# Pooling mixer and three-dilation attention step over prompt and sample tokens

A Trainium2 kernel in Tile, and a series of changes to it. Each change is traced through the code, then its result is given.

The kernel normalises the prompt in four quarters of 512 tokens, with eight sample tokens riding on the first, and runs a pooling mixer, then dilated attention in three groups, then an output projection and final norm. Every large product splits its operands into a rounded high part and a remainder, and `dense` accumulates three of the cross terms in one PSUM bank. Work is a list of units whose generators yield between batches of matmuls; `tick` counts down deferred functions and advances side generators such as the attention pipeline. Intermediate tensors go through DRAM tiles such as `h1d`, `qkd` and `vd`. Tile places the semaphores from the reads and writes in the order in which the code emits them, and a tile's slot passes on only when its readers are done.

## The inputs

The reference program's inputs, by name, type and shape:

~~~text
x_prompt: float32 [1, 2048, 1024]
x_sample: float32 [8, 1, 1024]
state_pool: float32 [1, 8, 15, 1024]
cache_kv_w128: float32 [8, 128, 2, 16, 64]
cache_kv_w512: float32 [8, 512, 2, 16, 64]
cache_kv_w2048: float32 [8, 512, 2, 16, 64]
g_a: float32 [1, 1024]
w_a_in: float32 [1, 1024, 2048]
w_a_group: float32 [1, 4, 256, 256]
a_scale: float32 [1, 1024]
w_a_out: float32 [1, 1024, 1024]
g_kv: float32 [1024]
w_kv: float32 [1024, 6144]
g_b: float32 [1, 1024]
w_b_in: float32 [1, 1024, 4096]
w_b_out: float32 [1, 1024, 1024]
g_final: float32 [1024]
~~~

## The kernel

This version passes the check below. Parts that the changes do not touch are left out, as marked.

~~~python
import math
from contextlib import ExitStack
import numpy as np
import concourse.bacc as bacc
import concourse.bass as bass
import concourse.tile as tile
from concourse import mybir
from concourse.bass_utils import run_bass_kernel_spmd
from concourse._compat import with_exitstack
F32 = mybir.dt.float32
F32R = mybir.dt.float32r
AF = mybir.ActivationFunctionType
OP = mybir.AluOpType
AX = mybir.AxisListType
P = 128
D = 1024
KT = D // P
SEQ = 2048
NB = 8
HALF = 1024
TOT = SEQ + NB
NQ = 4
QN = SEQ // NQ
WINDOWS = (2, 4, 8, 16)
NSTATE = 15
NPAIR = 8
DIL = (1, 4, 16)
NCACHE = (128, 128, 32)
NKEY = sum(NCACHE)
NEW0 = NKEY
NSC = NKEY + 3
EPS = 1e-6
QSCALE = 0.125
BIG = 3.0e38
Q0_CHUNKS = ((0, 256), (256, 520))
Q_CHUNKS = ((0, 512),)
C_CHUNKS = tuple((max(0, 296 * i - 8), min(296 * i + 288, TOT)) for i in range(7))
CM = 296
ATTN_RATE = 0.9
SA_LAST = 0.8
WB_RATE = 0.7
def half_col(hf):
    return 0 if hf == 0 else HALF + NB
@with_exitstack
def step_kernel(ctx: ExitStack, tc: tile.TileContext, a: dict):
    nc = tc.nc
    vec, act, pool, pe = nc.vector, nc.scalar, nc.gpsimd, nc.tensor
    load_dma = store_dma = nc.sync.dma_start
    const = ctx.enter_context(tc.tile_pool(name="const", bufs=1))
    dram = ctx.enter_context(tc.tile_pool(name="dram", bufs=1, space=bass.MemoryType.DRAM))
    psum = ctx.enter_context(tc.tile_pool(name="psum", bufs=2, space=bass.MemoryType.PSUM))
    def ps_tile(tag, name):
        return psum.tile([P, 512], F32, tag=tag, name=name)
    G_A, G_KV, G_B, A_SC, G_F = range(5)
    gvec = const.tile([P, 5, KT], F32, name="gvec")
    load_dma(gvec, a["gvec"])
    gq = const.tile([P, KT], F32, name="gq")
    vec.tensor_scalar(gq, gvec[:, G_B], -QSCALE, None, op0=OP.mult)
    ones = const.tile([P, P], F32, name="ones")
    vec.memset(ones, 1.0)
    ident = const.tile([P, P], F32, name="ident")
    h1d = [dram.tile([P, TOT], F32, name=f"h1d{k}") for k in range(KT)]
    sgd = [dram.tile([P, TOT], F32, name=f"sgd{k}") for k in range(NPAIR)]
    yd = [dram.tile([P, TOT], F32, name=f"yd{k}") for k in range(NPAIR)]
    qkd = [[[dram.tile([2, 64, 2, SEQ], F32, name=f"{'qk'[kind]}d{g}_{p}") for p in range(NPAIR)]
            for g in range(3)] for kind in range(2)]
    vd = [[dram.tile([SEQ, P], F32, name=f"vd{g}_{p}") for p in range(NPAIR)] for g in range(3)]
    wp = ctx.enter_context(tc.tile_pool(name="wp", bufs=2))
    big_ctx = ctx.enter_context(ExitStack())
    big_x = big_ctx.enter_context(tc.tile_pool(name="bigx", bufs=1))
    low_ctx = ctx.enter_context(ExitStack())
    rpool = low_ctx.enter_context(tc.tile_pool(name="rpool", bufs=1))
    big_y = low_ctx.enter_context(tc.tile_pool(name="bigy", bufs=1))
    smp = rpool.tile([P, NPAIR, 3, 3, NB], F32, name="smp")
    sgs = rpool.tile([P, NPAIR, NB], F32, name="sgs")
    rstd2 = {}
    hn2 = {}
    N = type("N", (), {})()
# ... lines 79 to 89 left out
    def q_pair(pl, i, name):
        if pl is big_y and i == 1:
            return tuple(Two([pl.tile([P, KH2, QN], F32R, tag=f"{x}1{j}", name=f"{name}{x}{j}") for j in range(2)])
                         for x in "hl")
        return tuple(pl.tile([P, KT, QN + NB], F32R, tag=f"{x}{i}", name=f"{name}{x}") for x in "hl")
    def w_dma(src, buf):
        st = (wp, N.w1)[buf].tile([P, KT, P], F32, tag=f"wst{buf}", name="wst", bufs=1)
        load_dma(st, src)
        return st
    def w_scale(st, gs):
        pool.tensor_tensor(st, st, gs[:, :, None].to_broadcast([P, KT, P]), OP.mult)
    def w_split(st, eng, out):
# ... lines 102 to 104 left out
    ring = [wp.tile([P, 4, KH2, P], F32R, name=f"ring{x}", bufs=1) for x in "hl"]
# ... lines 106 to 113 left out
    class Unit:
        pair = False
        def __init__(self, src, gs, eng, run):
            self.src, self.gs, self.eng, self.go = src, gs, eng, run
        def load(self):
            self.st = w_dma(self.src, self.buf)
        def scale(self):
            if self.gs is not None:
                w_scale(self.st, self.gs)
        def hi(self):
            self.w = slot2()
            act.activation(self.w[0], self.st, AF.Copy)
        def lo(self):
            for k in ((0, KT),) if self.eng is pool else ((0, KH2), (KH2, KT)):
                k = slice(*k)
                self.eng.tensor_sub(self.w[1][:, k], self.st[:, k], self.w[0][:, k].bitcast(F32))
        def run(self):
            return self.go(self.w)
    class Pair:
        pair = True
        def __init__(self, parity, src, gs, run):
            self.par, self.src, self.gs, self.go = parity, src, gs, run
            self.st, self.w = [None, None], {}
        def load(self, i):
            if self.par == 0:
                self.st[i] = w_dma(self.src[i], i)
            else:
                self.st[i] = N.praw[i]
                load_dma(self.st[i], self.src[i])
            self.a = {(i_, j): (self.st[i_][:, j * KH2:(j + 1) * KH2] if self.st[i_] is not None else None)
                      for i_ in range(2) for j in range(2)}
        def scale(self, i):
            w_scale(self.st[i], self.gs[i])
        def s1(self):
            self.t = N.bt.tile([P, KH2, P], F32, name="ws1")
# ... lines 149 to 155 left out
        def raw(self, o):
            return self.t if o == 3 else self.a[((0, 0), (0, 1), (0, 0), None, (1, 0), (0, 1), (1, 1))[o]]
        def hi(self, o):
            self.w[o] = slot()
            act.activation(self.w[o][0], self.raw(o), AF.Copy)
        def lo(self, o):
            vec.tensor_sub(self.w[o][1], self.raw(o), self.w[o][0].bitcast(F32))
        def run(self):
            return self.go(self.w)
    def q_chunks(q):
        return Q0_CHUNKS if q == 0 else Q_CHUNKS
    def dense(w, x, chunks, evac, kt=KT, ws=slice(0, P), tags=("d",)):
        (wh, wl), (xh, xl) = w, x
        for c0, c1 in chunks:
            n = c1 - c0
            ps = ps_tile(tags[N.turn % len(tags)], "psd")
            N.turn += 1
            cnt = 0
            for k in range(kt):
                for i, (u, v) in enumerate(((wh, xh), (wh, xl), (wl, xh))):
                    pe.matmul(ps[:, :n], u[:, k, ws], v[:, k, c0:c1], start=(k == 0 and i == 0),
                              stop=(k == kt - 1 and i == 2))
                    cnt += n
                    if cnt >= 4096 and not (k == kt - 1 and i == 2):
                        cnt = 0
                        yield
            evac(ps, c0, c1)
            yield
    def rstd_from(acc, rstd, n, diag):
        for _ in rstd_steps(acc, rstd, n, diag):
            pass
    def rstd_steps(acc, rstd, n, diag, wait=0):
# ... lines 188 to 190 left out
        for b in range(nb):
            o = min(b * P, n - P)
            pe.matmul(ps[:, b:b + 1], acc[:, o:o + P], ones[:, 0:1], start=True, stop=True)
        v, t, r = (const.tile([P, 8], F32, name=f"rs{x}", bufs=2)[:, :nb] for x in range(3))
        vec.tensor_scalar(v, ps[:, :nb], 1.0 / D, EPS, op0=OP.mult, op1=OP.add)
# ... lines 196 to 215 left out
    def do(fn, *args):
        items.append(lambda: fn(*args))
    def unit(src, gs, eng, run):
        items.append(Unit(src, gs, eng, run))
    def defer(ticks, fn):
        deferred.append([ticks, fn])
    def flush():
        while deferred:
            deferred.pop(0)[1]()
    def tick():
        for d in deferred:
            d[0] -= 1
        for d in [d for d in deferred if d[0] <= 0]:
            deferred.remove(d)
            d[1]()
        for sd in list(sides):
            sd[2] += sd[1]
            while sd[2] >= 1.0 and sd in sides:
                sd[2] -= 1.0
                if next(sd[0], 0) == 0:
                    sides.remove(sd)
    def side(gen, rate, name=None):
        sides.append([gen, rate, 0.0, name])
    def finish(name=None):
        for sd in list(sides):
            if name is None or sd[3] == name:
                for _ in sd[0]:
                    pass
                sides.remove(sd)
    def plan(u, nxt, nn):
        acts = {}
        def at(step, *fns):
            acts.setdefault(step, []).extend(fns)
        if u.pair:
# ... lines 250 to 261 left out
            else:
                at(1, nxt.load)
                at(3, nn.load)
                at(10, nxt.scale)
                at(12, nxt.hi)
                at(14, nxt.lo)
        elif nxt is not None and nxt.pair:
            at(0, lambda: nxt.scale(0), lambda: nxt.scale(1))
            at(3, lambda: nxt.hi(0), nxt.s1)
            at(4, lambda: nxt.lo(0))
            at(5, lambda: nxt.hi(1), nxt.s3)
            at(6, lambda: nxt.lo(1), nxt.s2)
        elif nxt is not None:
            at(0, nxt.scale)
            at(1, nxt.hi)
            at(2, nxt.lo)
            if nn is not None and nn.pair:
                at(2, lambda: nn.load(0))
                at(3, lambda: nn.load(1))
            elif nn is not None:
                at(2, nn.load)
        return acts
    def stream():
        units = [it for it in items if not callable(it)]
        for i, u in enumerate(units):
            u.buf = max(N.attn_unit + 1 - i, 0) % 2
        for u in units[:2]:
# ... lines 289 to 312 left out
    def q_len(q):
        return QN + (NB if q == 0 else 0)
    def open_a():
        N.actx = ExitStack()
        ac = N.actx.enter_context(tc.tile_pool(name="aconst", bufs=1, side="right"))
        N.work = N.actx.enter_context(tc.tile_pool(name="awork", bufs=7, side="right"))
        N.ap = N.actx.enter_context(tc.tile_pool(name="apair", bufs=1, side="right"))
        N.invc = ac.tile([P, 4, 16], F32, name="invc")
        N.state = N.nwork.tile([P, KT, NB, NSTATE], F32, tag="xk", name="state")
        N.us_o = ac.tile([P, KT, NB], F32, name="us_o")
        N.poolp_o = ac.tile([P, KT, NSTATE], F32, name="poolp_o")
        N.halo = ac.tile([P, KT, 16], F32, name="halo")
# ... lines 325 to 329 left out
    def work_tile(name, tag="w", bufs=None):
        return N.work.tile([P, 16 + QN + NB], F32, tag=tag, name=name, bufs=bufs)
# ... lines 332 to 353 left out
    def norm_sum(q):
# ... lines 355 to 357 left out
        for k in range(KT):
            xk = load_x(q, k)
            if last is not None:
                last()
            def last(k=k, xk=xk):
                if k == 0:
                    act.activation(acc[:, :n], xk[:, :n], AF.Square)
# ... lines 365 to 370 left out
    def norm_split(q):
# ... lines 372 to 376 left out
        for k in range(KT):
            xk = load_x(q, k)
            if last is not None:
                last()
            def last(k=k, xk=xk):
                vec.scalar_tensor_tensor(xk[:, :n], xk[:, :n], gvec[:, G_A, k:k + 1], rstd[:, :n],
                                         op0=OP.mult, op1=OP.mult)
# ... lines 384 to 390 left out
    A_TAGS = ("d", "s", "t")
    def prep_g(g):
        st = work_tile("gst")
        load_dma(st[:, :4 * P], a["wG"][g].rearrange("p k c -> p (k c)"))
        gh = N.ap.tile([P, 4 * P], F32R, name="gh")
        gl = N.ap.tile([P, 4 * P], F32R, name="gl")
# ... lines 397 to 401 left out
    def run_u(q, g, j):
        def run(w):
            n, ct, win = q_len(q), 2 * g + j, WINDOWS[g]
            if j == 0:
                N.R[g] = (N.ap.tile([P, 2, QN + NB], F32R, tag="rh", name="rh"),
                          N.ap.tile([P, 2, QN + NB], F32R, tag="rl", name="rl"))
            else:
                prep_g(g)
            rh, rl = N.R[g]
            ue = work_tile("ue")
            vec.tensor_copy(ue[:, 0:16], N.halo[:, ct])
            def ev(ps, c0, c1):
                if q == 0:
                    vec.tensor_tensor(ue[:, 16 + c0:16 + c1], ps[:, :c1 - c0], N.rstd[:, c0:c1], OP.mult)
                else:
                    act.activation(ue[:, 16 + c0:16 + c1], ps[:, :c1 - c0], AF.Copy)
                if c1 == n:
                    defer(1, window)
            def window():
                us = ue[:, 16 + QN:16 + QN + NB]
                if q < NQ - 1:
                    vec.tensor_copy(N.halo[:, ct], ue[:, QN:QN + 16])
                else:
                    vec.tensor_copy(N.poolp_o[:, ct], ue[:, QN + 1:QN + 16])
                cur, sh, lo = ue, 1, 0
                while sh < win:
                    nx = work_tile("sw")
                    lo += sh
                    vec.tensor_add(nx[:, lo:16 + QN], cur[:, lo:16 + QN], cur[:, lo - sh:16 + QN - sh])
                    cur, sh = nx, 2 * sh
                r = work_tile("r")
                vec.scalar_tensor_tensor(r[:, :QN], cur[:, 16:16 + QN], 1.0 / win, ue[:, 16:16 + QN],
                                         op0=OP.mult, op1=OP.subtract)
                if q == 0:
                    vec.tensor_mul(cur[:, 16:32], cur[:, 16:32], N.invc[:, g])
                    vec.tensor_sub(r[:, 0:16], cur[:, 16:32], ue[:, 16:32])
                    ss = N.ap.tile([P, NB], F32, name="ss")
                    vec.tensor_reduce(ss, N.state[:, ct, :, NSTATE - (win - 1):], AX.X, OP.add)
                    vec.tensor_add(ss, ss, us)
                    vec.scalar_tensor_tensor(r[:, QN:QN + NB], ss, 1.0 / win, us, op0=OP.mult, op1=OP.subtract)
                    vec.tensor_copy(N.us_o[:, ct], us)
                act.activation(rh[:, j, :n], r[:, :n], AF.Copy)
                pool.tensor_sub(rl[:, j, :n], r[:, :n], rh[:, j, :n].bitcast(F32))
            yield from dense(w, N.hn, q_chunks(q), ev, tags=A_TAGS)
        return run
    def group_product(q, ct):
        n = q_len(q)
        g, j = divmod(ct, 2)
        yh, yl = N.y
        y = work_tile("y")
        sg = N.SG[ct]
        def ev(ps, c0, c1):
            vec.scalar_tensor_tensor(y[:, c0:c1], ps[:, :c1 - c0], gvec[:, A_SC, ct:ct + 1],
                                     sg[:, c0:c1], op0=OP.mult, op1=OP.mult)
        for _ in dense(N.gw, N.R[g], q_chunks(q), ev, kt=2, ws=slice(j * P, j * P + P), tags=("o",)):
            pass
        act.activation(yh[:, ct, :n], y[:, :n], AF.Copy)
        vec.tensor_sub(yl[:, ct, :n], y[:, :n], yh[:, ct, :n].bitcast(F32))
    def run_g(q, ct):
        def run(w):
            sg = N.SG[ct] = work_tile("sg", "sg", 3)
            n = q_len(q)
            def ev(ps, c0, c1):
                if q == 0:
                    vec.tensor_tensor(sg[:, c0:c1], ps[:, :c1 - c0], N.rstd[:, c0:c1], OP.mult)
                    act.activation(sg[:, c0:c1], sg[:, c0:c1], AF.Silu)
                else:
                    act.activation(sg[:, c0:c1], ps[:, :c1 - c0], AF.Silu)
                if c1 == n:
                    defer(2, lambda: group_product(q, ct))
            yield from dense(w, N.hn, q_chunks(q), ev, tags=A_TAGS)
        return run
    def run_o(q, ct):
        def run(w):
            n = q_len(q)
            if ct == 0:
                N.acc2 = work_tile("acc2", "acc", 1)
            xk = load_x(q, ct)
            acc2 = N.acc2
            def ev(ps, c0, c1):
                vec.tensor_add(xk[:, c0:c1], ps[:, :c1 - c0], xk[:, c0:c1])
                if c1 < n:
                    return
                for d0, o, m in q_pieces(q):
                    store_dma(h1d[ct][:, d0:d0 + m], xk[:, o:o + m])
                if ct == 0:
                    act.activation(acc2[:, :n], xk[:, :n], AF.Square)
                else:
                    sq = work_tile("sq2")
                    act.activation(sq[:, :n], xk[:, :n], AF.Square)
                    pool.tensor_add(acc2[:, :n], acc2[:, :n], sq[:, :n])
                if ct == KT - 1:
                    r2 = rstd2[q] = rpool.tile([P, QN + NB], F32, tag="rstd2", name="rstd2", bufs=2)
                    defer(2, lambda: rstd_from(acc2, r2, n, work_tile("nv")))
            yield from dense(w, N.y, q_chunks(q), ev, tags=A_TAGS)
        return run
    def norm_b(q):
        n = q_len(q)
        hh, hl = hn2[q] = q_pair(big_y if q < 2 else big_x, q % 2, f"hn2_{q}")
        for k in range(0, KT, 2):
            xk = N.nwork.tile([P, 2, QN + NB], F32, tag="xk", name="xk2")
            for i in range(2):
                for c0, o, m in q_pieces(q):
                    load_dma(xk[:, i, o:o + m], h1d[k + i][:, c0:c0 + m])
            yield
            yield
            r2 = rstd2[q][:, None, :n].to_broadcast([P, 2, n])
            vec.tensor_tensor(xk[:, :, :n], xk[:, :, :n], r2, OP.mult)
            act.activation(hh[:, k:k + 2, :n], xk[:, :, :n], AF.Copy)
            pool.tensor_sub(hl[:, k:k + 2, :n], xk[:, :, :n], hh[:, k:k + 2, :n].bitcast(F32))
            yield
    def norm_stage():
        N.raw = {}
        for q in (2, 3):
            N.raw[q] = big_y.tile([P, KT, QN], F32, tag="hl"[q - 2] + "0", name="xraw")
# ... lines 517 to 519 left out
    def norm_late(q):
        hh, hl = hn2[q] = q_pair(big_x, q % 2, f"hn2_{q}")
        raw = N.raw[q]
        r2 = rstd2[q][:, None, :QN].to_broadcast([P, 2, QN])
        for k in range(0, KT, 2):
            vec.tensor_tensor(raw[:, k:k + 2], raw[:, k:k + 2], r2, OP.mult)
            act.activation(hh[:, k:k + 2, :QN], raw[:, k:k + 2], AF.Copy)
            pool.tensor_sub(hl[:, k:k + 2, :QN], raw[:, k:k + 2], hh[:, k:k + 2, :QN].bitcast(F32))
    def xblock(j, q):
        return [t[:, j * KH2:(j + 1) * KH2, :] for t in hn2[q]]
    def make_t():
        b11, b12, b21, b22 = (xblock(j, q) for j in range(2) for q in range(2))
        pairs = [q_pair(big_x, i, f"t{i}") for i in range(2)]
        t1, t2, t3, t4 = ([t[:, j * KH2:(j + 1) * KH2] for t in pr] for pr in pairs for j in range(2))
        N.xops = (b11, b21, t2, t1, t3, b22, t4)
        M = QN + NB
        def split(t, tmp, sl, n):
            act.activation(t[0][:, sl, :n], tmp[:, :, :n], AF.Copy)
            defer(1, lambda: pool.tensor_sub(t[1][:, sl, :n], tmp[:, :, :n], t[0][:, sl, :n].bitcast(F32)))
        for kk in range(0, KH2, 2):
            sl = slice(kk, kk + 2)
            h = lambda t, n=QN, o=0: t[0][:, sl, o:n].bitcast(F32)
            lo = lambda t, n=QN, o=0: t[1][:, sl, o:n].bitcast(F32)
            tmp = N.nwork.tile([P, 2, M], F32, tag="xk", name="tmp")
            w = tmp[:, :, :QN]
            vec.tensor_sub(w, h(b12), h(b11))
            vec.tensor_add(w, w, lo(b12))
            vec.tensor_sub(w, w, lo(b11))
            split(t1, tmp, sl, QN)
            yield
            yield
            vec.tensor_sub(w, h(b22), w)
            vec.tensor_add(w, w, lo(b22))
            vec.tensor_add(tmp[:, :, QN:], h(b11, M, QN), lo(b11, M, QN))
            split(t2, tmp, sl, M)
            yield
            yield
            vec.tensor_sub(tmp, h(b21, M), tmp)
            vec.tensor_add(tmp, tmp, lo(b21, M))
            split(t4, tmp, sl, M)
            yield
            w = tmp = N.bt.tile([P, 2, QN], F32, tag="xs", name="tmp3")
            vec.tensor_sub(w, h(b22), h(b12))
            vec.tensor_add(w, w, lo(b22))
            vec.tensor_sub(w, w, lo(b12))
            split(t3, tmp, sl, QN)
            yield
    N.nwork = low_ctx.enter_context(tc.tile_pool(name="nwork", bufs=1))
# ... lines 568 to 601 left out
    def open_b():
        N.bctx = ctx.enter_context(ExitStack())
        N.bc = N.bctx.enter_context(tc.tile_pool(name="bconst", bufs=1, side="right"))
        N.bw = N.bctx.enter_context(tc.tile_pool(name="bwork", bufs=2, side="right"))
        N.bw2 = None
        N.sctx = ctx.enter_context(ExitStack())
        N.bt = N.sctx.enter_context(tc.tile_pool(name="btmp", bufs=1, side="right"))
        N.sp = N.sctx.enter_context(tc.tile_pool(name="sample", bufs=1, side="right"))
        N.cs2 = N.bc.tile([P, HALF], F32, name="cs2")
        N.cs = N.sp.tile([80, 2], F32, name="cs")
        load_dma(N.cs, a["cs_s"])
    def half_tables(hf):
        load_dma(N.cs2, a["cs2"][:, hf * HALF:(hf + 1) * HALF])
    def dense_h(hf, w, evac):
        for qq in range(2):
            q = 2 * hf + qq
            yield from dense(w, hn2[q], q_chunks(q),
                             lambda ps, c0, c1: evac(ps, qq, qq * QN + c0, min(c1, QN) - c0, c1 > QN))
    def run_gate(hf, ct):
        def run(w):
            sg = N.bw.tile([P, HALF], F32, tag="w", name="sgb")
            def ev(ps, qq, o, m, smpl):
                act.activation(sg[:, o:o + m], ps[:, :m], AF.Silu)
                if smpl:
                    act.activation(sgs[:, ct], ps[:, m:m + NB], AF.Silu)
            yield from dense_h(hf, w, ev)
            c = half_col(hf)
            defer(1, lambda: store_dma(sgd[ct][:, c:c + HALF], sg))
        return run
    class Rope:
        def __init__(self, hf, g):
            self.hf, self.g, self.xs, self.units = hf, g, None, []
        def gather(self, kind, p, raw):
            if self.xs is None:
                self.xs = N.bc.tile([P, HALF], F32, name="xs")
            xs, u = self.xs, len(self.units)
            self.units.append((kind, p, raw))
            for b in range(2):
                x0, r0 = 32 * u + 16 * b, 64 * b
                load_dma(xs[x0:x0 + 16], raw[r0:r0 + 16])
                load_dma(xs[64 + x0:72 + x0], raw[r0 + 8:r0 + 16])
                load_dma(xs[72 + x0:80 + x0], raw[r0:r0 + 8])
            if u == 1:
                defer(3, self.turn)
# ... lines 646 to 656 left out
        def split(self, kind, p, raw):
# ... lines 658 to 665 left out
            rh = N.bw.tile([P, HALF], F32R, name="rh", bufs=1)
# ... lines 667 to 679 left out
    def run_qk(hf, kind, g, p):
        def run(w):
            raw = raw_tile()
            if kind == 1:
                N.rope = Rope(hf, g)
            rp = N.rope
            def ev(ps, qq, o, m, smpl):
                act.activation(in_order(raw, g, o, m), as_order(ps, g, m), AF.Copy)
                if smpl:
                    vec.tensor_copy(smp[:, p, kind, g], ps[:, m:m + NB])
                if o + m == HALF:
                    defer(1, lambda: rp.gather(kind, p, raw))
            yield from dense_h(hf, w, ev)
        return run
    done = {}
    N.nraw = 0
    def raw_tile():
        N.nraw += 1
        if N.nraw % 3 == 0 and N.bw2 is not None:
            return N.bw2.tile([P, HALF], F32, name="raw3")
        return N.bw.tile([P, HALF], F32, tag="w", name="raw")
    def turn_v(hf, g, p, qq, vT):
        pt = ps_tile("t" if hf else "o", "pvt")
        for b in range(4):
            pe.transpose(pt[:, b * P:(b + 1) * P], vT[:, b * P:(b + 1) * P], ident)
        t0 = hf * HALF + qq * QN
        vt = v_tile(qq)
        act.activation(vt, pt.rearrange("p (b c) -> p b c", b=4), AF.Copy)
        by_block = lambda ap: ap.rearrange("(b t) c -> t b c", t=P)
        store_dma(by_block(vd[g][p][t0:t0 + QN]), vt)
        last = t0 + QN == SEQ
        if last:
            done[p, g] = done.get((p, g), 0) + 1
        if g == 2:
            store_dma(by_block(a["o_v2"][p][t0:t0 + QN]), vt)
        elif last:
            store_dma(by_block(a[f"o_v{g}"][p]), vt[:, (3, 0)[g]:])
    def v_tile(i):
        shape = [P, 4, P]
        if N.bw2 is not None:
            return N.bw2.tile(shape, F32, name="vt", bufs=2)
        if i % 2:
            return N.nwork.tile(shape, F32, tag="xk", name="vt")
        return N.bt.tile(shape, F32, tag="xs", name="vt")
    def run_v(hf, g, p):
        def run(w):
            vT = [N.bw.tile([P, QN], F32, tag="v", name="vT", bufs=2) for _ in range(2)]
            def ev(ps, qq, o, m, smpl):
                act.activation(vT[qq][:, o - qq * QN:o - qq * QN + m], ps[:, :m], AF.Copy)
                if smpl:
                    vec.tensor_copy(smp[:, p, 2, g], ps[:, m:m + NB])
                if o + m == (qq + 1) * QN:
                    defer(2, lambda: turn_v(hf, g, p, qq, vT[qq]))
            yield from dense_h(hf, w, ev)
        return run
    def run_pair(par, kind, heads, hooks):
        def run(w):
            if par == 0:
                dst = [N.bw.tile([P, HALF], F32, tag="w", name="raw") for _ in range(2)]
# ... lines 739 to 761 left out
            def after(i):
                x = bank["x"]
                if i == 0:
                    for c in range(2):
                        copy(0, 256 * c, x[c], 256)
                    act.activation(sample(0), x[1][:, 256:256 + NB], AF.Copy)
                elif i == 1:
                    v = bank["v"]
                    for c in range(2):
                        add(0, 256 * c, v[c], 256)
                    vec.tensor_add(sample(0), sample(0), v[1][:, 256:256 + NB])
                elif i == 2:
                    for c in range(2):
                        copy(0, QN + 256 * c, x[c], 256)
                elif i == 3:
                    copy(1, QN, bank["y"][0], QN)
                elif i == 4:
                    for c in range(2):
                        add(1, QN + 256 * c, x[c], 256)
                elif i == 5:
                    add(0, QN, bank["y"][0], QN)
                    post(0)
                else:
                    for c in range(2):
                        copy(1, 256 * c, x[c], 256)
                    act.activation(sample(1), x[1][:, 256:256 + NB], AF.Copy)
                    post(1)
            for i, (b, n) in enumerate((("x", QN + NB), ("v", QN + NB), ("x", QN + NB), ("y", QN), ("x", QN),
                                        ("y", QN), ("x", QN + NB))):
                first = b not in bank
                if first:
                    bank[b] = [ps_tile({"x": "ds"[par], "v": "o", "y": "t"}[b], f"pw{b}")
                               for _ in range(1 if b == "y" else 2)]
                (wh, wl), (xh, xl) = w[i], N.xops[i]
                chunks = [(0, n)] if b == "y" else [(0, 256), (256, n)]
                for ps, (c0, c1) in zip(bank[b], chunks):
                    cnt = 0
                    for k in range(KH2):
                        for j, (u, v) in enumerate(((wh, xh), (wh, xl), (wl, xh))):
                            pe.matmul(ps[:, :c1 - c0], u[:, k], v[:, k, c0:c1], start=(first and k == 0 and j == 0),
                                      stop=(k == KH2 - 1 and j == 2), skip_group_check=True)
                            cnt += 1
                            if b == "y" and cnt == 6:
                                yield
                    if c0 == 0 and b != "y":
                        yield
                after(i)
# ... lines 809 to 811 left out
        return run
    def gate_unit(hf, ct):
        unit(a["wQ"][24 + ct], gvec[:, G_B], vec, run_gate(hf, ct))
    def source(kind, g, p):
        if kind == 0:
            return a["wQ"][g * NPAIR + p], gq
        return a["wKV"][(2 * g + kind - 1) * NPAIR + p], gvec[:, G_KV]
# ... lines 819 to 823 left out
    tokd = [dram.tile([2, 3, NB, P], F32, name=f"tokd{p}") for p in range(NPAIR)]
    pd = [dram.tile([16, NSC], F32, name=f"pd{p}") for p in range(NPAIR)]
    def sample_attn(p):
        sp = N.sp
        sm = sp.tile([80, 48], F32, name="sm")
# ... lines 829 to 841 left out
        sb = sp.tile([48, P], F32, name="sb")
# ... lines 843 to 846 left out
        for g in range(3):
            nk = NCACHE[g]
            n = nk + (3 if g == 2 else 0)
            kt_ = sp.tile([P, D], F32, tag="s4", name="skt", bufs=2)
            qb = sp.tile([P, D], F32, tag="s4", name="sqb", bufs=2)
# ... lines 852 to 861 left out
            sg_t = sp.tile([P, 16], F32, name=f"sg_t{g}")
# ... lines 863 to 870 left out
        st = sp.tile([16, 4], F32, name="sst")
        vec.tensor_reduce(st[:, 0:1], pt[:16, :NSC], AX.X, OP.min)
        prob = sp.tile([16, NSC], F32, name="prob")
# ... lines 874 to 878 left out
        ys = sp.tile([P, NB], F32, name="ys")
        for b0, b1 in ((0, 3), (3, 6), (6, 8)):
            m = b1 - b0
            vt = sp.tile([P, D], F32, tag="s4", name="svt", bufs=2)[:, :m * NSC].rearrange("p (b k) -> p b k", b=m)
            pb = sp.tile([P, D], F32, tag="s4", name="spb", bufs=2)[:, :m * NSC].rearrange("p (b k) -> p b k", b=m)
# ... lines 884 to 896 left out
    def start_attention():
# ... lines 898 to 903 left out
        N.bw2 = N.b2ctx.enter_context(tc.tile_pool(name="bwork2", bufs=1, side="right"))
# ... lines 905 to 910 left out
    def open_pairs():
        finish("mt")
        flush()
        b12 = [big_y.tile([P, KH2 * QN], F32, tag=f"{x}10", name=f"pair{x}") for x in "hl"]
# ... lines 915 to 921 left out
    for p in range(0, NPAIR, 2):
        for g in range(3):
            for kind in (1, 0, 2):
                last = p == NPAIR - 2 and g == 2 and kind == 2
                pair_unit(kind, ((g, p), (g, p + 1)),
                          {1: norm_stage, 3: lambda: norm_late(2)} if last else {})
        do(lambda p=p: side(both_samples(p), SA_LAST if p == NPAIR - 2 else 0.6, f"sa{p}"))
    do(lambda: norm_late(3))
    do(flush)
    do(half_tables, 1)
    for p in range(NPAIR):
        for g in range(3):
# ... lines 934 to 936 left out
            if p == 0 and g == 0:
                N.attn_unit = sum(not callable(it) for it in items)
                do(start_attention)
    for ct in range(NPAIR):
        gate_unit(1, ct)
    statd = [[dram.tile([4, SEQ], F32, name=f"statd{g}_{p}") for p in range(NPAIR)] for g in range(2)]
    wrow = [dram.tile([12, SEQ], F32, name=f"wrow{p}") for p in range(NPAIR)]
    def prompt_attn():
        actx = N.tctx = ctx.enter_context(ExitStack())
        mk = lambda name, bufs: actx.enter_context(tc.tile_pool(name=name, bufs=bufs))
        tcn, tl, tw, tot, tst = mk("tconst", 1), mk("tload", 2), mk("twork", 2), mk("tot", 1), mk("tst", 1)
        mask = tcn.tile([P, 2 * P], F32, name="mask")
        load_dma(mask, a["mask"])
        sel = tcn.tile([P, 3, P], F32R, name="sel")
        raw = tl.tile([P, 640], F32, tag="kt", name="raws", bufs=3)[:, :3 * P]
        load_dma(raw, a["sel"].rearrange("p g c -> p (g c)"))
        act.activation(sel, raw.rearrange("p (g c) -> p g c", g=3), AF.Copy)
        spread = [tcn.tile([P, 512], F32, name=f"spread{i}") for i in range(2)]
# ... lines 955 to 957 left out
        C, V, OT, ST, PH = {}, {}, {}, {}, {}
        n_chunks = NPAIR * 12
        CST, SM, PO, PB = {}, {}, {}, {}
        def where(ci):
            return ci // 12, (ci % 12) // 4, ci % 4
        def load_qk(ci, h):
            p, g, c = where(ci)
            kt_ = tl.tile([P, 640], F32, name="kt", bufs=3)
            k0 = P * first_block(ci)
            load_dma(kt_[:, k0:], qkd[1][g][p][h].rearrange("d x n -> (d x) n")[:, 512 * c - P + k0:512 * c + 512])
            qt = tl.tile([P, 2, 512], F32, name="qt", bufs=3)
            for u in range(2):
                load_dma(qt.rearrange("(d u) x n -> u d x n", u=2)[u], qkd[0][g][p][h][:, :, 512 * c:512 * c + 512])
            C[ci, h] = (qt.bitcast(F32R), kt_.bitcast(F32R))
        def first_block(ci):
            p, g, c = where(ci)
            return 0 if g == 0 and c > 0 else 1
        def load_v(ci):
            p, g, c = where(ci)
            vr = tl.tile([P, 5, P], F32, name="vr", bufs=1)
            V[ci] = vr
            b0 = first_block(ci)
            v = vd[g][p]
            if g == 0:
                src = v[512 * c - P + P * b0:512 * c + 512, :].rearrange("(b t) c -> t b c", t=P)
            elif g == 1:
                src = v.rearrange("(b t r) c -> r t b c", t=P, r=4)[c]
            else:
                src = v.rearrange("(t r) c -> t r c", r=16)[:, 4 * c:4 * c + 4]
            load_dma(vr[:, b0:], src)
        def split_v(ci):
            b0 = first_block(ci)
            vr = V[ci][:, b0:].rearrange("p b (h d) -> p b h d", h=2)
            vt = V[ci] = tl.tile([P, 5, 2, 2, 64], F32R, name="vt")
# ... lines 992 to 995 left out
        def qk(i):
            ci, h, b2 = i // 4, (i // 2) % 2, i % 2
            p, g, c = where(ci)
            qt, kt_ = C[ci, h]
            if ci % 4 == 0 and h == 0 and b2 == 0:
                ST[p, g] = tst.tile([P, 2, 2, 16], F32, tag=f"st{g}", name=f"st{g}")
            st = ST[p, g]
            ps = ps_tile("s", "pss")
            prs = []
            for bb in range(2):
                b = 2 * b2 + bb
                lo = 0 if prevs(g, c)[b] else P
                sl = slice(bb * 256 + lo, bb * 256 + 256)
                kc = slice(b * P + lo, b * P + 256)
                qc = slice(b * P, b * P + P)
                for x in range(2):
                    pe.matmul(ps[:, sl], qt[:, x, qc], kt_[:, kc], start=x == 0, stop=x == 1)
                prs.append((lo, sl, (b * 4 + c) if g == 1 else 4 * c + b))
            SM[i] = [(lo, sl, col, st, h, ps) for lo, sl, col in prs]
        def softmax_max(i):
            for n_, (lo, sl, col, st, h, ps) in enumerate(SM[i]):
                pr = tw.tile([P, 256], F32, name="pr", bufs=6)
# ... lines 1018 to 1037 left out
        def p_hi(i):
            pv, s = PH[i]
            PB[i] = [tw.tile([P, 4, P], F32R, name=f"p{x}", bufs=3) for x in "hl"]
# ... lines 1041 to 1044 left out
        def pvo(i):
# ... lines 1046 to 1058 left out
            for n_, (kb, slots) in enumerate(todo):
                q0 = (2 * b2 + slots[0] // 2) * P
                q1 = q0 + len(slots) * P
                xh, xl = (t[:, slots[0]:slots[0] + len(slots)].rearrange("p s c -> p (s c)") for t in (ph, pl))
                first, last = b2 == 0 and n_ == 0, b2 == 1 and n_ == len(todo) - 1
                vh, vl = vt[:, kb + 1, h, 0], vt[:, kb + 1, h, 1]
                if g == 2:
                    for x, (u, v) in enumerate(((vh, xh), (vl, xh), (vh, xl))):
                        pe.matmul(po[0:64, q0:q1], u, v, start=(first and x == 0), stop=(last and x == 2),
                                  skip_group_check=True)
                    continue
                pe.matmul(po[:, q0:q1], vt[:, kb + 1, h].rearrange("p x d -> p (x d)"), xh, start=first,
                          stop=False, skip_group_check=True)
                pe.matmul(po[0:64, q0:q1], vh, xl, start=False, stop=last, skip_group_check=True)
        def o_up(i):
            if where(i // 4)[1] < 2:
                otmp = tw.tile([64, 512], F32, name="otmp", bufs=1)
                act.activation(otmp, PO[i // 2][64:128], AF.Copy)
                PO[i // 2] = (PO[i // 2], otmp)
        def o_add(i):
            ci, h = i // 4, (i // 2) % 2
            p, g, c = where(ci)
            r0 = 64 * h
            if g == 0 and h == 0:
                OT[p, 0, c] = tot.tile([P, 512], F32, name="ot0", bufs=5)
            elif c == 0 and h == 0:
                OT[p, g] = tot.tile([P, SEQ], F32, name=f"ot{g}")
# ... lines 1086 to 1093 left out
        def stats_nat(p, g):
            if g == 0:
                CST[p] = tst.tile([P, 3, 4, 16], F32, name="cst", bufs=2)
            cst = CST[p][:, g]
            st = ST[p, g]
            if g == 0:
                pt = ps_tile("t", "pmt")
                pe.transpose(pt[:64, :P], st.rearrange("p s h n -> p (s h n)"), ident)
                s0 = tst.tile([64, P], F32, name="s0")
# ... lines 1103 to 1112 left out
        def merge(p):
            cst = CST.pop(p)
            mm = tst.tile([P, 2, 16], F32, name="mm")
            vec.tensor_tensor(mm, cst[:, 0, 0:2], cst[:, 1, 0:2], OP.min)
            vec.tensor_tensor(mm, mm, cst[:, 2, 0:2], OP.min)
            ee = tst.tile([P, 3, 2, 16], F32, name="ee")
            vec.tensor_sub(ee, mm[:, None].to_broadcast([P, 3, 2, 16]), cst[:, :, 0:2])
            act.activation(ee, ee, AF.Exp)
            el = tst.tile([P, 3, 2, 16], F32, name="el")
# ... lines 1122 to 1127 left out
            ws = tst.tile([P, 6, 2, 16], F32R, name="ws")
# ... lines 1129 to 1158 left out
        while t < n_steps + 7 or extra:
            ci = t // 4
            if t < n_steps:
                while nq < min(t // 2 + 3, 2 * n_chunks) and done.get(where(nq // 2)[:2]) == 3:
                    load_qk(nq // 2, nq % 2)
                    nq += 1
                if nq <= t // 2:
                    yield
                    continue
            if ns < nv and t >= 4 * ns + 1:
                split_v(ns)
                ns += 1
            if nv < min((t + 3) // 4 + 1, (nq + 1) // 2, ns + 1):
                load_v(nv)
                nv += 1
            if t < n_steps:
                qk(t)
            if 0 <= t - 1 < n_steps:
                softmax_exp(t - 1)
            if 0 <= t - 2 < n_steps:
                tp(t - 2)
                p_hi(t - 2)
            if 0 <= t - 3 < n_steps:
                p_lo(t - 3)
            if 0 <= t - 4 < n_steps:
                pvo(t - 4)
                if t % 2 == 1:
# ... lines 1186 to 1204 left out
    def open_c():
# ... lines 1206 to 1208 left out
        N.cw = ctx.enter_context(tc.tile_pool(name="cw", bufs=1))
# ... lines 1210 to 1213 left out
    def load_wb():
        for ct in range(KT):
            st = w_dma(a["wB"][ct], 1)
            yield
            wh, wl = N.wb[ct] = [N.cw.tile([P, KT, P], F32R, name=f"wb{x}{ct}") for x in "hl"]
# ... lines 1219 to 1221 left out
    def prep_y(i):
        c0, c1 = C_CHUNKS[i]
        n = c1 - c0
        if i == 0:
            yh, yl = (N.cw.tile([P, KT, n], F32R, name=f"cy0{x}") for x in "hl")
        else:
            yh, yl = (big_x.tile([P, KT, CM], F32R, tag=f"{x}{(i + 1) % 2}", name=f"cy{x}") for x in "hl")
# ... lines 1229 to 1231 left out
        for k in range(KT):
            yt = N.cin.tile([P, w], F32, name="cyt", bufs=2)
            load_dma(yt[:, :n], yd[k][:, c0:c1])
            gt = N.cin.tile([P, w], F32, name="cgt", bufs=2)
# ... lines 1236 to 1246 left out
    def out_y(i, h2, acc):
        c0, c1 = C_CHUNKS[i]
        n = c1 - c0
        rs = N.cin.tile([P, CM], F32, name="crs")
        wait = 0 if i == len(C_CHUNKS) - 1 else 1
        for _ in range(wait):
            yield
        yield from rstd_steps(acc, rs, n, N.cin.tile([P, CM], F32, name="cdiag"), 2 * wait)
        yield
        for ct in range(KT):
            vec.scalar_tensor_tensor(h2[:, ct, :n], h2[:, ct, :n], gvec[:, G_F, ct:ct + 1], rs[:, :n],
                                     op0=OP.mult, op1=OP.mult)
            store_dma(a["o_y"][ct, :, c0:c1], h2[:, ct, :n])
            yield
    def output():
        N.bctx.close()
        last = len(C_CHUNKS) - 1
        with tc.tile_pool(name="cin", bufs=1, side="right") as N.cin:
            for i, (c0, c1) in enumerate(C_CHUNKS):
# ... lines 1266 to 1268 left out
                acc = N.cin.tile([P, CM], F32, name="cacc", bufs=2)
                h2 = N.cin.tile([P, KT, CM], F32, name="ch2", bufs=2)
                for ct in range(KT):
                    load_dma(h2[:, ct, :n], h1d[ct][:, c0:c1])
                    def ev(ps, x0, x1):
# ... lines 1274 to 1276 left out
                        else:
                            sq = N.cin.tile([P, CM], F32, name="csq", bufs=1)
                            act.activation(sq[:, :n], h2[:, ct, :n], AF.Square)
                            (vec if i == last else pool).tensor_add(acc[:, :n], acc[:, :n], sq[:, :n])
                    for _ in dense(N.wb[ct], N.cy[i], ((0, n),), ev, tags=A_TAGS):
                        tick()
# ... lines 1283 to 1285 left out
            flush()
    do(finish, "attn")
    do(finish, "wb")
    do(finish, "py")
    do(flush)
# ... lines 1291 to 1321 left out
_OUTS = {
# ... lines 1323 to 1327 left out
def kernel(x_prompt, x_sample, state_pool, cache_kv_w128, cache_kv_w512, cache_kv_w2048,
           g_a, w_a_in, w_a_group, a_scale, w_a_out, g_kv, w_kv, g_b, w_b_in, w_b_out, g_final):
    A = lambda v: np.asarray(v)
# ... lines 1331 to 1350 left out
    ins = {k: np.ascontiguousarray(v) for k, v in ins.items()}
    nc = bacc.Bacc("TRN2", target_bir_lowering=False, num_devices=1)
    aps, arrays = {}, {}
    for k, v in ins.items():
        arrays[f"in_{k}"] = v
        aps[k] = nc.dram_tensor(f"in_{k}", v.shape, mybir.dt.from_np(v.dtype), kind="ExternalInput").ap()
    for k, shape in _OUTS.items():
        aps[k] = nc.dram_tensor(k, shape, F32, kind="ExternalOutput").ap()
    with tile.TileContext(nc, schedule_with_timeline_sim=True) as tc:
# ... lines 1360 to 1367 left out
    pool_sample = np.concatenate([o["o_pools"], u_s], axis=1)[None]
    k0 = o["o_k0"].reshape(D, P).T
    k1 = o["o_k1"].reshape(D, 4, P).transpose(2, 1, 0).reshape(512, D)
    k2 = o["o_k2"].reshape(2, D, 16, 64).transpose(0, 3, 2, 1).reshape(SEQ, D)
# ... lines 1372 to 1379 left out
~~~

## The check

Each version is built for the chip and then run in the instruction-level simulator with its race detector on. The run must end, and the outputs must be finite and agree with the reference within bounds. A version can fail by a data race (a PSUM bank conflict among them), a semaphore race, a deadlock, NaN or inf, wrong values, a read of memory that it has not written, or a refusal by the build. The simulator fills memory that was never written with NaN and refuses most reads of bytes that still belong to an earlier tile. Tile gives a tile its slot at its first write; tiles of one tag take their slots in the order in which the code first writes them, while other ready work may be reordered; a deadlock over slots is found when the kernel is built.

## Change 1, to the kernel above

~~~diff
--- before.py
+++ after.py
@@ -1067,9 +1067,9 @@
                         pe.matmul(po[0:64, q0:q1], u, v, start=(first and x == 0), stop=(last and x == 2),
                                   skip_group_check=True)
                     continue
-                pe.matmul(po[:, q0:q1], vt[:, kb + 1, h].rearrange("p x d -> p (x d)"), xh, start=first,
-                          stop=False, skip_group_check=True)
-                pe.matmul(po[0:64, q0:q1], vh, xl, start=False, stop=last, skip_group_check=True)
+                for x, v in enumerate((xh, xl)):
+                    pe.matmul(po[:, q0:q1], vt[:, kb + 1, h].rearrange("p x d -> p (x d)"), v, start=(first and x == 0),
+                              stop=(last and x == 1), skip_group_check=True)
         def o_up(i):
             if where(i // 4)[1] < 2:
                 otmp = tw.tile([64, 512], F32, name="otmp", bufs=1)
~~~

For groups 0 and 1, the change replaces the 64-row `vh`·`xl` matmul in `pvo` with a full 128-row matmul, so both `xh` and `xl` multiply the joined high and low values. Two things are to be checked: whether rows 64 to 127 of `po` still hold only terms that `o_up` and `o_add` should add, and whether the moved `start` and `stop` flags open and close each accumulation correctly.

The stationary operand `vt[:, kb + 1, h].rearrange("p x d -> p (x d)")` has 128 columns: 0 to 63 are `vh` and 64 to 127 are `vl`. With `xh` moving, rows 0 to 63 of `po` receive vh·xh and rows 64 to 127 vl·xh. With `xl`, rows 0 to 63 receive vh·xl, the product of the removed matmul, and rows 64 to 127 gain vl·xl. `o_up` carries all of `PO[i // 2][64:128]` into `otmp`. The value is vh + vl and the probability xh + xl, so vl·xl is the fourth term of the same product and belongs in that half.

`first` holds only for `b2 == 0` and `n_ == 0`, and `x == 0` narrows it to the first matmul into `po`. It writes 128 rows, hence four quadrants. By the Trainium skill's PSUM page, it clears the written bits of the whole bank there; later matmuls overwrite where a bit is clear and add where it is set. `po` is 512 fp32, one bank. The `xl` matmul repeats columns `q0:q1`, so it adds. `stop` falls on `x == 1` of the last entry, the final matmul into `po`.

Verdict: it passes the check.

Result: the version passed the check.

## Change 2, to the kernel above

This one passes the check and is taken as given; a later change starts from it.

~~~diff
--- before.py
+++ after.py
@@ -695,7 +695,9 @@
     N.nraw = 0
     def raw_tile():
         N.nraw += 1
-        if N.nraw % 3 == 0 and N.bw2 is not None:
+        if N.bw2 is None and N.nraw % 4 > 1:
+            return N.pdst[N.nraw % 4 - 2]
+        if N.bw2 is not None and N.nraw % 3 == 0:
             return N.bw2.tile([P, HALF], F32, name="raw3")
         return N.bw.tile([P, HALF], F32, tag="w", name="raw")
     def turn_v(hf, g, p, qq, vT):
@@ -717,7 +719,7 @@
     def v_tile(i):
         shape = [P, 4, P]
         if N.bw2 is not None:
-            return N.bw2.tile(shape, F32, name="vt", bufs=2)
+            return N.bw2.tile(shape, F32, name="vt")
         if i % 2:
             return N.nwork.tile(shape, F32, tag="xk", name="vt")
         return N.bt.tile(shape, F32, tag="xs", name="vt")
~~~

## Change 3, on top of change 2

This one passes the check and is taken as given; a later change starts from it.

~~~diff
--- before.py
+++ after.py
@@ -36,8 +36,9 @@
 Q_CHUNKS = ((0, 512),)
 C_CHUNKS = tuple((max(0, 296 * i - 8), min(296 * i + 288, TOT)) for i in range(7))
 CM = 296
-ATTN_RATE = 0.9
-SA_LAST = 0.8
+ATTN_RATE = 1.0
+ATTN_LAST = 1.5
+SA_LAST = 1.2
 WB_RATE = 0.7
 def half_col(hf):
     return 0 if hf == 0 else HALF + NB
@@ -164,21 +165,26 @@
             return self.go(self.w)
     def q_chunks(q):
         return Q0_CHUNKS if q == 0 else Q_CHUNKS
-    def dense(w, x, chunks, evac, kt=KT, ws=slice(0, P), tags=("d",)):
+    def by_block(kt):
+        return [(k, i) for k in range(kt) for i in range(3)]
+    def by_term(kt, late=0):
+        return [(k, i) for i in range(3) for k in range(kt - late)] + by_block(kt)[3 * (kt - late):]
+    def dense(w, x, chunks, evac, kt=KT, ws=slice(0, P), tags=("d",), order=None):
         (wh, wl), (xh, xl) = w, x
+        terms = ((wh, xh), (wh, xl), (wl, xh))
+        order = order or by_block(kt)
         for c0, c1 in chunks:
             n = c1 - c0
             ps = ps_tile(tags[N.turn % len(tags)], "psd")
             N.turn += 1
             cnt = 0
-            for k in range(kt):
-                for i, (u, v) in enumerate(((wh, xh), (wh, xl), (wl, xh))):
-                    pe.matmul(ps[:, :n], u[:, k, ws], v[:, k, c0:c1], start=(k == 0 and i == 0),
-                              stop=(k == kt - 1 and i == 2))
-                    cnt += n
-                    if cnt >= 4096 and not (k == kt - 1 and i == 2):
-                        cnt = 0
-                        yield
+            for k, i in order:
+                u, v = terms[i]
+                pe.matmul(ps[:, :n], u[:, k, ws], v[:, k, c0:c1], start=(k, i) == order[0], stop=(k, i) == order[-1])
+                cnt += n
+                if cnt >= 4096 and (k, i) != order[-1]:
+                    cnt = 0
+                    yield
             evac(ps, c0, c1)
             yield
     def rstd_from(acc, rstd, n, diag):
@@ -273,8 +279,8 @@
             at(6, lambda: nxt.lo(1), nxt.s2)
         elif nxt is not None:
             at(0, nxt.scale)
-            at(1, nxt.hi)
-            at(2, nxt.lo)
+            at(int(nxt.gs is not None), nxt.hi)
+            at(2 if nxt.gs is not None else 1, nxt.lo)
             if nn is not None and nn.pair:
                 at(2, lambda: nn.load(0))
                 at(3, lambda: nn.load(1))
@@ -442,7 +448,8 @@
                     vec.tensor_copy(N.us_o[:, ct], us)
                 act.activation(rh[:, j, :n], r[:, :n], AF.Copy)
                 pool.tensor_sub(rl[:, j, :n], r[:, :n], rh[:, j, :n].bitcast(F32))
-            yield from dense(w, N.hn, q_chunks(q), ev, tags=A_TAGS)
+            order = by_block(KT) if q == 0 and ct == 0 else by_term(KT)
+            yield from dense(w, N.hn, q_chunks(q), ev, tags=A_TAGS, order=order)
         return run
     def group_product(q, ct):
         n = q_len(q)
@@ -469,7 +476,7 @@
                     act.activation(sg[:, c0:c1], ps[:, :c1 - c0], AF.Silu)
                 if c1 == n:
                     defer(2, lambda: group_product(q, ct))
-            yield from dense(w, N.hn, q_chunks(q), ev, tags=A_TAGS)
+            yield from dense(w, N.hn, q_chunks(q), ev, tags=A_TAGS, order=by_term(KT))
         return run
     def run_o(q, ct):
         def run(w):
@@ -493,7 +500,7 @@
                 if ct == KT - 1:
                     r2 = rstd2[q] = rpool.tile([P, QN + NB], F32, tag="rstd2", name="rstd2", bufs=2)
                     defer(2, lambda: rstd_from(acc2, r2, n, work_tile("nv")))
-            yield from dense(w, N.y, q_chunks(q), ev, tags=A_TAGS)
+            yield from dense(w, N.y, q_chunks(q), ev, tags=A_TAGS, order=by_term(KT, 0 if ct else 2))
         return run
     def norm_b(q):
         n = q_len(q)
@@ -616,7 +623,8 @@
         for qq in range(2):
             q = 2 * hf + qq
             yield from dense(w, hn2[q], q_chunks(q),
-                             lambda ps, c0, c1: evac(ps, qq, qq * QN + c0, min(c1, QN) - c0, c1 > QN))
+                             lambda ps, c0, c1: evac(ps, qq, qq * QN + c0, min(c1, QN) - c0, c1 > QN),
+                             order=by_block(KT) if hf else by_term(KT))
     def run_gate(hf, ct):
         def run(w):
             sg = N.bw.tile([P, HALF], F32, tag="w", name="sgb")
@@ -719,7 +727,7 @@
     def v_tile(i):
         shape = [P, 4, P]
         if N.bw2 is not None:
-            return N.bw2.tile(shape, F32, name="vt")
+            return N.bw2.tile(shape, F32, name="vt", bufs=2)
         if i % 2:
             return N.nwork.tile(shape, F32, tag="xk", name="vt")
         return N.bt.tile(shape, F32, tag="xs", name="vt")
@@ -936,7 +944,7 @@
             for kind in (1, 0):
                 unit(*source(kind, g, p), vec, run_qk(1, kind, g, p))
             unit(*source(2, g, p), vec, run_v(1, g, p))
-            if p == 0 and g == 0:
+            if p == 0 and g == 2:
                 N.attn_unit = sum(not callable(it) for it in items)
                 do(start_attention)
     for ct in range(NPAIR):
@@ -966,11 +974,13 @@
             p, g, c = where(ci)
             kt_ = tl.tile([P, 640], F32, name="kt", bufs=3)
             k0 = P * first_block(ci)
-            load_dma(kt_[:, k0:], qkd[1][g][p][h].rearrange("d x n -> (d x) n")[:, 512 * c - P + k0:512 * c + 512])
+            for x in range(2):
+                load_dma(kt_[64 * x:64 * x + 64, k0:], qkd[1][g][p][h][:, x, 512 * c - P + k0:512 * c + 512])
             qt = tl.tile([P, 2, 512], F32, name="qt", bufs=3)
-            for u in range(2):
-                load_dma(qt.rearrange("(d u) x n -> u d x n", u=2)[u], qkd[0][g][p][h][:, :, 512 * c:512 * c + 512])
-            C[ci, h] = (qt.bitcast(F32R), kt_.bitcast(F32R))
+            load_dma(qt[0:64], qkd[0][g][p][h][:, :, 512 * c:512 * c + 512])
+            qr = qt.bitcast(F32R)
+            pool.tensor_copy(qr[64:128], qr[0:64])
+            C[ci, h] = (qr, kt_.bitcast(F32R))
         def first_block(ci):
             p, g, c = where(ci)
             return 0 if g == 0 and c > 0 else 1
@@ -1173,6 +1183,10 @@
             if nv < min((t + 3) // 4 + 1, (nq + 1) // 2, ns + 1):
                 load_v(nv)
                 nv += 1
+            if t == n_steps - 16:
+                for sd in sides:
+                    if sd[3] == "attn":
+                        sd[1] = ATTN_LAST
             if t < n_steps:
                 qk(t)
             if 0 <= t - 1 < n_steps:
~~~

## Change 4, on top of change 3

~~~diff
--- before.py
+++ after.py
@@ -531,7 +531,8 @@
         for k in range(0, KT, 2):
             vec.tensor_tensor(raw[:, k:k + 2], raw[:, k:k + 2], r2, OP.mult)
             act.activation(hh[:, k:k + 2, :QN], raw[:, k:k + 2], AF.Copy)
-            pool.tensor_sub(hl[:, k:k + 2, :QN], raw[:, k:k + 2], hh[:, k:k + 2, :QN].bitcast(F32))
+            (pool, vec)[k % 4 // 2].tensor_sub(hl[:, k:k + 2, :QN], raw[:, k:k + 2],
+                                               hh[:, k:k + 2, :QN].bitcast(F32))
     def xblock(j, q):
         return [t[:, j * KH2:(j + 1) * KH2, :] for t in hn2[q]]
     def make_t():
~~~

The change alternates the subtraction that forms `hl` in `norm_late` between the Pool and Vector engines, two `k` blocks at a time. Two things are to be checked: whether the Vector subtractions can wait for `hh` and the slot of `hl` without holding back work that must free that slot, and whether every block of `hl` is written exactly once, after its `hh` block and from the scaled `raw`.

`norm_late` takes `hh` and `hl` from `q_pair(big_x, q % 2, ...)`, tags `h0`/`l0` or `h1`/`l1`, which `make_t` gave to the `t` pairs. A high tile and its low partner are operands of the same three-term matmuls, emitted before the slot's next tile is written. Those matmuls read the old tiles and need nothing that `norm_late` writes. At k = 0 `act.activation(hh[:, k:k + 2, :QN], ...)` already waits for the high slot, and Pool's subtraction, the first write of `hl`, follows it; the first Vector subtraction comes at k = 2. Any Vector wait on the low slot therefore points only at earlier work, and no circle closes.

`range(0, KT, 2)` gives k = 0, 2, 4, 6, and `k % 4 // 2` gives 0, 1, 0, 1: Pool, Vector, Pool, Vector. Each iteration writes one disjoint pair of blocks, so blocks 0 to 7 are written once each. The Trainium skill's VectorE page says that queue order alone does not protect a Vector read after a Vector write. Here the Vector scaling of `raw` is followed by the ACT copy that reads it, and the subtraction waits for that copy's `hh`, so scaled `raw` has landed.

Verdict: it passes the check.

Result: the version passed the check.

## Change 5, to the kernel above

~~~diff
--- before.py
+++ after.py
@@ -164,21 +164,27 @@
             return self.go(self.w)
     def q_chunks(q):
         return Q0_CHUNKS if q == 0 else Q_CHUNKS
-    def dense(w, x, chunks, evac, kt=KT, ws=slice(0, P), tags=("d",)):
+    def by_term(kt):
+        return [(k, i) for i in range(3) for k in range(kt)]
+    def by_block(kt, late=0):
+        first = [(k, i) for k, i in by_term(kt) if k < kt - late] if late else []
+        return first + [(k, i) for k in range(kt - late if late else 0, kt) for i in range(3)]
+    def dense(w, x, chunks, evac, kt=KT, ws=slice(0, P), tags=("d",), order=None):
         (wh, wl), (xh, xl) = w, x
+        terms = ((wh, xh), (wh, xl), (wl, xh))
+        order = order or by_term(kt)
         for c0, c1 in chunks:
             n = c1 - c0
             ps = ps_tile(tags[N.turn % len(tags)], "psd")
             N.turn += 1
             cnt = 0
-            for k in range(kt):
-                for i, (u, v) in enumerate(((wh, xh), (wh, xl), (wl, xh))):
-                    pe.matmul(ps[:, :n], u[:, k, ws], v[:, k, c0:c1], start=(k == 0 and i == 0),
-                              stop=(k == kt - 1 and i == 2))
-                    cnt += n
-                    if cnt >= 4096 and not (k == kt - 1 and i == 2):
-                        cnt = 0
-                        yield
+            for k, i in order:
+                u, v = terms[i]
+                pe.matmul(ps[:, :n], u[:, k, ws], v[:, k, c0:c1], start=(k, i) == order[0], stop=(k, i) == order[-1])
+                cnt += n
+                if cnt >= 4096 and (k, i) != order[-1]:
+                    cnt = 0
+                    yield
             evac(ps, c0, c1)
             yield
     def rstd_from(acc, rstd, n, diag):
@@ -273,8 +279,8 @@
             at(6, lambda: nxt.lo(1), nxt.s2)
         elif nxt is not None:
             at(0, nxt.scale)
-            at(1, nxt.hi)
-            at(2, nxt.lo)
+            at(int(nxt.gs is not None), nxt.hi)
+            at(2 if nxt.gs is not None else 1, nxt.lo)
             if nn is not None and nn.pair:
                 at(2, lambda: nn.load(0))
                 at(3, lambda: nn.load(1))
@@ -442,7 +448,8 @@
                     vec.tensor_copy(N.us_o[:, ct], us)
                 act.activation(rh[:, j, :n], r[:, :n], AF.Copy)
                 pool.tensor_sub(rl[:, j, :n], r[:, :n], rh[:, j, :n].bitcast(F32))
-            yield from dense(w, N.hn, q_chunks(q), ev, tags=A_TAGS)
+            order = by_block(KT) if q == 0 and ct == 0 else None
+            yield from dense(w, N.hn, q_chunks(q), ev, tags=A_TAGS, order=order)
         return run
     def group_product(q, ct):
         n = q_len(q)
@@ -468,7 +475,7 @@
                 else:
                     act.activation(sg[:, c0:c1], ps[:, :c1 - c0], AF.Silu)
                 if c1 == n:
-                    defer(2, lambda: group_product(q, ct))
+                    defer(3, lambda: group_product(q, ct))
             yield from dense(w, N.hn, q_chunks(q), ev, tags=A_TAGS)
         return run
     def run_o(q, ct):
@@ -493,7 +500,7 @@
                 if ct == KT - 1:
                     r2 = rstd2[q] = rpool.tile([P, QN + NB], F32, tag="rstd2", name="rstd2", bufs=2)
                     defer(2, lambda: rstd_from(acc2, r2, n, work_tile("nv")))
-            yield from dense(w, N.y, q_chunks(q), ev, tags=A_TAGS)
+            yield from dense(w, N.y, q_chunks(q), ev, tags=A_TAGS, order=by_block(KT, 2) if ct == 0 else None)
         return run
     def norm_b(q):
         n = q_len(q)
@@ -612,11 +619,11 @@
         load_dma(N.cs, a["cs_s"])
     def half_tables(hf):
         load_dma(N.cs2, a["cs2"][:, hf * HALF:(hf + 1) * HALF])
-    def dense_h(hf, w, evac):
+    def dense_h(hf, w, evac, order=None):
         for qq in range(2):
             q = 2 * hf + qq
             yield from dense(w, hn2[q], q_chunks(q),
-                             lambda ps, c0, c1: evac(ps, qq, qq * QN + c0, min(c1, QN) - c0, c1 > QN))
+                             lambda ps, c0, c1: evac(ps, qq, qq * QN + c0, min(c1, QN) - c0, c1 > QN), order=order)
     def run_gate(hf, ct):
         def run(w):
             sg = N.bw.tile([P, HALF], F32, tag="w", name="sgb")
@@ -689,7 +696,7 @@
                     vec.tensor_copy(smp[:, p, kind, g], ps[:, m:m + NB])
                 if o + m == HALF:
                     defer(1, lambda: rp.gather(kind, p, raw))
-            yield from dense_h(hf, w, ev)
+            yield from dense_h(hf, w, ev, by_block(KT) if kind == 1 and g == 0 and p == 0 else None)
         return run
     done = {}
     N.nraw = 0
@@ -796,13 +803,14 @@
                 chunks = [(0, n)] if b == "y" else [(0, 256), (256, n)]
                 for ps, (c0, c1) in zip(bank[b], chunks):
                     cnt = 0
-                    for k in range(KH2):
-                        for j, (u, v) in enumerate(((wh, xh), (wh, xl), (wl, xh))):
-                            pe.matmul(ps[:, :c1 - c0], u[:, k], v[:, k, c0:c1], start=(first and k == 0 and j == 0),
-                                      stop=(k == KH2 - 1 and j == 2), skip_group_check=True)
-                            cnt += 1
-                            if b == "y" and cnt == 6:
-                                yield
+                    terms = ((wh, xh), (wh, xl), (wl, xh))
+                    for k, j in by_term(KH2):
+                        u, v = terms[j]
+                        pe.matmul(ps[:, :c1 - c0], u[:, k], v[:, k, c0:c1], start=(first and k == 0 and j == 0),
+                                  stop=(k == KH2 - 1 and j == 2), skip_group_check=True)
+                        cnt += 1
+                        if b == "y" and cnt == 6:
+                            yield
                     if c0 == 0 and b != "y":
                         yield
                 after(i)
@@ -1278,7 +1286,8 @@
                             sq = N.cin.tile([P, CM], F32, name="csq", bufs=1)
                             act.activation(sq[:, :n], h2[:, ct, :n], AF.Square)
                             (vec if i == last else pool).tensor_add(acc[:, :n], acc[:, :n], sq[:, :n])
-                    for _ in dense(N.wb[ct], N.cy[i], ((0, n),), ev, tags=A_TAGS):
+                    for _ in dense(N.wb[ct], N.cy[i], ((0, n),), ev, tags=A_TAGS,
+                                   order=by_block(KT) if i == 0 and ct == 0 else None):
                         tick()
                 finish("py")
                 side(out_y(i, h2, acc), 0.6, "oy")
~~~

The change makes term-by-term the default matmul order in `dense` and `run_pair`, keeps block order in chosen places, splits unscaled weights earlier, and defers `group_product` by three ticks. Two things are to be checked: whether `run_pair`'s `start` and `stop` still fall on its first and last matmuls, and whether `group_product` writes the last blocks of `N.y` before `run_o`'s first chunk reads them, for every `q`.

`by_term(KH2)` runs its term index outermost, so its first entry is (0, 0) and its last (KH2 - 1, 2). `run_pair` starts on `first and k == 0 and j == 0` and stops on `k == KH2 - 1 and j == 2`, exactly those entries. The first product in a bank still opens it at its first matmul, and every product still stops at its last.

At q = 0, `ev` of `run_g(0, 7)` queues `group_product(0, 7)` with count 3. The yield after that evacuation leaves 2. `run_o(0, 0)` then multiplies `N.y` on chunk (0, 256) in the order `by_block(KT, 2)`: 18 matmuls on blocks 0 to 5, then three each on 6 and 7. At 256 columns `cnt` reaches 4096 at matmul 16, and that yield leaves 1. The other eight matmuls add 2048, so no yield falls among them.

Matmul 22 is (7, 0) and reads `yh[:, 7]`. Only the yield after this chunk's evacuation brings the count to 0 and emits `act.activation(yh[:, ct, :n], y[:, :n], AF.Copy)` for that block. The read precedes its write in the code, so Tile has nothing to wait for and the bytes were never filled. For later q, chunks of 512 yield at matmuls 8 and 16, before matmul 19; only q = 0 breaks.

Verdict: it reads memory that it has not written, or goes out of bounds.

Result: the version read memory that it had not written, or went out of bounds.

~~~text
RuntimeError: Attempt to read data for sbuf tensor yh_334 (id: 37) accessed memory that's uninitialized
~~~
